# A change to a kernel

A Trainium2 kernel in Tile. Each change is traced through the code before it is run; then its result is given, and at the end why.

## The inputs

From the reference program:

~~~python
D_MODEL = 2048
BATCH = 1
SEQ = 1024
DEPTH = 1
DEC_BATCH = 1
DEC_SEQ = 256
PAST_LEN = 128
GRID_W = 64
NA_HEADS = 8
NA_HEAD_DIM = 128
NA_WIDTH = NA_HEADS * NA_HEAD_DIM
NA_WIN_ROWS = 8
NA_WIN_COLS = 16
ML_HEADS = 4
ML_HEAD_DIM = 256
ML_WIDTH = ML_HEADS * ML_HEAD_DIM
ML_CHUNK = 64
ML_CONV_W = 5
MIX_WIDTH = NA_WIDTH + ML_WIDTH
N_GATE_COLS = 2 * 2 * ML_HEADS
PROJ_COLS = 4 * NA_WIDTH + 5 * ML_WIDTH + N_GATE_COLS
RMS_EPS = 1e-6
kernel_name = 'hymba_na2d_mlstm_bidir_encoder'
_drawn_inputs = setup_inputs
def setup_inputs(seed: int = 0) -> dict:
    key = jax.random.key(seed)
    ks = jax.random.split(key, 12)
    nrm = jax.random.normal
    x_prompt = nrm(ks[0], (BATCH, SEQ, D_MODEL), jnp.float32)
    x_sample = nrm(ks[1], (DEC_BATCH, DEC_SEQ, D_MODEL), jnp.float32)
    ln_w = 1.0 + 0.02 * nrm(ks[2], (DEPTH, D_MODEL), jnp.float32)
    w_in = nrm(ks[3], (DEPTH, D_MODEL, PROJ_COLS), jnp.float32) * (D_MODEL ** -0.5)
    na_rpb = 0.1 * nrm(ks[4], (DEPTH, NA_HEADS, 2 * NA_WIN_ROWS - 1, 2 * NA_WIN_COLS - 1), jnp.float32)
    ml_conv_w = nrm(ks[5], (DEPTH, ML_CONV_W, 2 * ML_WIDTH), jnp.float32) * (ML_CONV_W ** -0.5)
    ml_conv_b = 0.02 * nrm(ks[6], (DEPTH, 2 * ML_WIDTH), jnp.float32)
    ig_b = 0.1 * nrm(ks[7], (DEPTH, 2, 1, ML_HEADS), jnp.float32)
    fg_b = jnp.linspace(3.0, 6.0, ML_HEADS, dtype=jnp.float32)[None, None, None, :] + 0.1 * nrm(ks[8], (DEPTH, 2, 1, ML_HEADS), jnp.float32)
    ml_gate_b = jnp.concatenate([ig_b, fg_b], axis=2)
    ml_norm_w = 1.0 + 0.02 * nrm(ks[9], (DEPTH, ML_WIDTH), jnp.float32)
    w_out = nrm(ks[10], (DEPTH, MIX_WIDTH, D_MODEL), jnp.float32) * (MIX_WIDTH ** -0.5)
    final_norm_w = 1.0 + 0.02 * nrm(ks[11], (D_MODEL,), jnp.float32)
    return {'x_prompt': x_prompt, 'x_sample': x_sample, 'ln_w': ln_w, 'w_in': w_in, 'na_rpb': na_rpb,
            'ml_conv_w': ml_conv_w, 'ml_conv_b': ml_conv_b, 'ml_gate_b': ml_gate_b, 'ml_norm_w': ml_norm_w,
            'w_out': w_out, 'final_norm_w': final_norm_w}
def setup_inputs(seed=0):
    import zlib
    import numpy as np
    out = dict(_drawn_inputs(seed))
    spreads = {}
    factors = {'ln_w': 6.038, 'na_rpb': 7.48, 'ml_conv_b': 8.0, 'ml_norm_w': 8.0, 'final_norm_w': 2.903}
    for name, (base, spread) in spreads.items():
        noise = np.random.default_rng([zlib.crc32(name.encode()), seed]).standard_normal(out[name].shape)
        drawn = base * np.exp(spread * noise) if base else spread * noise
        out[name] = __import__('jax').numpy.asarray(drawn.astype(out[name].dtype))
    for name, factor in factors.items():
        out[name] = (out[name] * factor).astype(out[name].dtype)
    return out
~~~

## The kernel

This version passes the check below. Parts that the changes do not touch are left out, as marked.

~~~python
from contextlib import ExitStack
import concourse.bass as bass
import concourse.tile as tile
from concourse import mybir
from concourse.masks import make_identity
from concourse._compat import with_exitstack
F32 = mybir.dt.float32
F32R = mybir.dt.float32r
AF = mybir.ActivationFunctionType
ALU = mybir.AluOpType
P = 128
D = 2048
KT = D // P
TS = 256
TP = 1024
TT = TS + TP
GA, GB = 768, 512
GSZ, GOF = (GA, GB), (0, GA)
NA_H, ML_H = 8, 4
EPS = 1e-6
NEG = -1.0e30
NCH = 56
HALF = GA // 2
NU = 8
VW, VP = 258, 272
NRA, NWS, NWT, NPC, NPO = 3, 8, 4, 5, 6
NAK = 384
KC0 = (0, 8, 24, 32)
BKIND = (0, 1, 1, 2)
BIAS_S = 6 * NAK
# ... lines 31 to 36 stand in the diff
    tc: tile.TileContext,
    xT: bass.AP,
    xtok: bass.AP,
    w_in: bass.AP,
    w_g: bass.AP,
    w_o: bass.AP,
    lnw: bass.AP,
    rpb_tab: bass.AP,
    conv_w: bass.AP,
    conv_b: bass.AP,
# ... lines 47 to 50 left out
):
    nc = tc.nc
    V, S, G, PE, DM = nc.vector, nc.scalar, nc.gpsimd, nc.tensor, nc.sync
    const = ctx.enter_context(tc.tile_pool(name="const", bufs=1))
    dram = ctx.enter_context(tc.tile_pool(name="spill", bufs=1, space=bass.MemoryType.DRAM))
    ps = ctx.enter_context(tc.tile_pool(name="ps", bufs=3, space=bass.MemoryType.PSUM))
    def f(ap):
        return ap.bitcast(F32)
    def bank(tag, name):
        return ps.tile([P, 512], F32, tag=tag, name=name, bufs=3 if tag == "pr" else 5)
    pT = [dram.tile([P, TT], F32, tag=f"pT{n}", name=f"pT{n}") for n in range(NCH)]
    vD = [dram.tile([TT, 256], F32, tag=f"vD{u}", name=f"vD{u}") for u in range(NU)]
    mixT = [dram.tile([P, TT], F32, tag=f"mx{k}", name=f"mx{k}") for k in range(KT)]
    aD = {
        s: dram.tile([ML_H, T // 256, 2, 256], F32, tag=f"aD{s}", name=f"aD{s}")
        for s, T in (("s", TS), ("p", TP))
# ... lines 67 to 72 stand in the diff
    G.memset(ones, 1.0)
    def tri(t, cm, base, fill_true):
        G.memset(t, fill_true[0])
        G.affine_select(
            out=t, in_=t, pattern=[[-cm, P]], base=base, channel_multiplier=cm,
            compare_op=ALU.is_ge, fill=fill_true[1],
        )
        return t
    mhalf = const.tile([P, 16], F32, tag="mhalf", name="mhalf")
    G.memset(mhalf, -0.5)
    lnw_sb = const.tile([P, KT], F32, tag="lnw", name="lnw_sb")
    DM.dma_start(lnw_sb, lnw)
# ... lines 85 to 87 left out
    def rsqrt_mean(out, ssum, n, count):
        G.tensor_scalar(out, ssum, 1.0 / count, EPS, op0=ALU.mult, op1=ALU.add)
        G.tensor_tensor(out, out, mhalf[:, :n], op=ALU.pow)
    def x_raw(pool, shape, tag, bufs, g, k):
        raw = pool.tile([P, shape], F32, tag=tag, name=f"xr{g}_{k}", bufs=bufs)[:, : GSZ[g]]
        DM.dma_start(raw, xT[:, k, GOF[g] : GOF[g] + GSZ[g]])
        return raw
    def x_square(g, i):
        t, q = divmod(i, 2)
        r0 = GOF[g] + t * P
        raw = wa.tile([P, 1024], F32, tag="ra", name=f"xq{g}_{i}", bufs=NRA)
        DM.dma_start(raw, xtok[r0 : r0 + P, q * 1024 : (q + 1) * 1024])
        S.activation(raw, raw, AF.Square, accum_out=ssq[g][:, t, q : q + 1])
    def x_rstd(g):
        n = GSZ[g] // P
        rc = rcs[g][:, :n]
        V.tensor_reduce(rc, ssq[g][:, :n], axis=mybir.AxisListType.X, op=ALU.add)
        rsqrt_mean(rc, rc, n, float(D))
    def x_stats(g, dgs):
        rc, rb = rcs[g], rbs[g]
        n = GSZ[g] // P // 2
        for c in range(2):
            b = bank("a", f"rsps{g}_{c}")
            dg = dgs(c)
            for t in range(n):
                ts_ = slice(t * P, (t + 1) * P)
                V.tensor_scalar(
                    dg[:, ts_], ident, rc[:, c * n + t : c * n + t + 1], None, op0=ALU.mult
                )
            PE.matmul(b[:, : n * P], ones, dg[:, : n * P], start=True, stop=True)
            V.tensor_copy(rb[:, c * n * P : (c + 1) * n * P], b[:, : n * P])
# ... lines 119 to 128 left out
    def split(hi, lo, src, scale=None):
        if scale is None:
            S.copy(hi, src)
            V.tensor_tensor(lo, src, f(hi), op=ALU.subtract)
        else:
            S.mul(hi, src, scale)
            V.scalar_tensor_tensor(lo, src, scale, f(hi), op0=ALU.mult, op1=ALU.subtract)
    def split_a(hi, lo, src):
        S.copy(hi, src)
        V.tensor_tensor(lo, src, f(hi), op=ALU.subtract)
    def out_scaled(o, src, rb, n):
        if n < KT0:
            V.scalar_tensor_tensor(o, src, float(P) ** -0.5, rb, op0=ALU.mult, op1=ALU.mult)
        else:
            V.tensor_tensor(o, src, rb, op=ALU.mult)
    r_ctx, a_ctx = ExitStack(), ExitStack()
    xr = r_ctx.enter_context(tc.tile_pool(name="xr", bufs=1, side="right"))
    xa = a_ctx.enter_context(tc.tile_pool(name="xa", bufs=1))
    wa = a_ctx.enter_context(tc.tile_pool(name="wa", bufs=2))
    xb11, xg = {}, {}
    for kk in range(8):
        xpool = xr if kk < 4 else xa
        xb11[kk] = xpool.tile([P, 2, HALF], F32R, tag=f"xb{kk}", name=f"xb{kk}")
        for g_ in range(3):
            xg[g_, kk] = xpool.tile([P, 2, 2, HALF], F32R, tag=f"xg{g_}_{kk}", name=f"xg{g_}_{kk}")
    rbs = [xa.tile([P, GA], F32, tag="rstdb0", name="rstdb0"), None]
    XSLOT = {2: (0, 0), 3: (0, 1), 6: (1, 0), 5: (1, 1), 4: (2, 0), 7: (2, 1)}
    def xop(i, kk, b_):
        if i == 1:
            return xb11[kk][:, b_]
        g_, c = XSLOT[i]
# ... lines 160 to 167 left out
    def first_tiles():
        names = ("pr", "pr", "pr", "a", "a", "a", "a", "a")
        pb = [bank(t, f"fb{j}")[:, :HALF] for j, t in enumerate(names)]
        raw = {}
        def ops(g_, kk):
            if (g_, kk) not in xg:
                xg[g_, kk] = xa.tile([P, 2, 2, HALF], F32R, tag=f"xg{g_}_{kk}", name=f"xg{g_}_{kk}")
# ... lines 175 to 190 left out
        def scale(kk, h):
# ... lines 192 to 195 left out
        def sums(kk):
# ... lines 197 to 204 left out
        for kk in range(8):
# ... lines 206 to 239 left out
            xs = {
# ... lines 241 to 254 left out
        Cn = [pc(f"fo{n}") for n in range(4)]
# ... lines 256 to 262 left out
        for kk in range(8 - LAG, 8):
# ... lines 264 to 278 left out
    def conv_taps(dst, src, ct, n, pad):
        S.activation(
            dst[:, :n], src[:, 2 - pad : 2 - pad + n], AF.Identity,
            bias=cb_sb[:, ct : ct + 1], scale=cw_sb[:, ct, 2:3],
        )
        for j in (0, 1, 3, 4):
            a = max(pad - j, 0)
            V.scalar_tensor_tensor(
                dst[:, a:n], src[:, a + j - pad : n + j - pad], cw_sb[:, ct, j : j + 1],
                dst[:, a:n], op0=ALU.mult, op1=ALU.add,
            )
            yield
        S.activation(src[:, :n], dst[:, :n], AF.Tanh, scale=0.5)
        V.scalar_tensor_tensor(
            dst[:, :n], src[:, :n], 1.0, dst[:, :n], op0=ALU.add, op1=ALU.mult
        )
    def finish_a(n1, Cn):
        nm = f"A{n1}"
        for j in range(2):
            if n1 >= NCH:
                break
            if QK0 <= n1 < OT0:
                ct = n1 - QK0 + j
                DM.dma_start(qb[ct], Cn[j][:, GA - 4 :])
                cv = pc(f"{nm}cv{j}")
                yield from conv_taps(cv, Cn[j], ct, GA - 2, 2)
                DM.dma_start(cD[ct][:, : GA - 2], cv[:, : GA - 2])
            else:
                if OT0 <= n1 < ZT0:
                    S.activation(Cn[j], Cn[j], AF.Tanh, scale=0.5)
                elif n1 >= GT0:
                    th = pc(f"{nm}th{j}")
# ... lines 311 to 325 left out
    def pair_a(n1, bg=iter(()), hook=None):
        nm = f"A{n1}"
        tags = ("pr", "pr", "pr", "a", "a", "a", "a")
        order = (1, 5, 6, 4, 7, 2, 3)
        bk = {i: bank(t, f"{nm}b{i}")[:, :HALF] for i, t in zip(order, tags)}
        Cn, C = [], []
        def scaled(q):
            out_scaled(C[q], C[q], rbs[0][:, (q % 2) * HALF : (q % 2 + 1) * HALF], n1)
        def plus(q, src, i):
            V.tensor_tensor(C[q], C[src], bk[i], op=ALU.add)
        def fold(i):
            if i == 1:
                S.copy(C[0], bk[1])
            elif i == 6:
                plus(1, 0, 6)
            elif i == 7:
# ... lines 342 to 347 left out
            elif i == 2:
                plus(0, 0, 2)
                scaled(0)
            elif i == 3:
                plus(1, 1, 3)
                scaled(1)
        for r in range(4):
            if r == 2 and hook is not None:
                hook()
            if r == 3:
                Cn += [pc(f"{nm}c{j}") for j in range(2)]
                C += [Cn[q // 2][:, (q % 2) * HALF : (q % 2 + 1) * HALF] for q in range(4)]
            raw = wa.tile([P, 1024], F32, tag="ra", name=f"{nm}r{r}", bufs=NRA)
            DM.dma_start(raw, w_in[n1 // 2, r])
            A = {(j, f_): raw[:, (2 * j + f_) * 256 :][:, :256] for j in range(2) for f_ in range(2)}
            def summed(i, x, y_, op):
                t = wa.tile([P, 256], F32, tag="wt", name=f"{nm}t{r}{i}", bufs=NWT)
                G.tensor_tensor(t, x, y_, op=op)
                return t
            src = {1: A[0, 0], 4: A[1, 1], 2: A[0, 1]}
            for i in order:
                if i == 5:
                    src[5] = summed(5, A[1, 0], A[1, 1], ALU.add)
                elif i == 6:
                    src[6] = summed(6, src[5], A[0, 0], ALU.subtract)
                elif i == 7:
# ... lines 374 to 379 stand in the diff
                    kk = 2 * r + q
                    mm_c(
                        bk[i], lambda a_: t[:, a_, q * P : (q + 1) * P],
                        lambda b_: xop(i, kk, b_), kk == 0, kk == 7,
                    )
                if r == 3:
                    fold(i)
                elif i in (5, 4, 2):
                    next(bg, None)
        for _ in bg:
            pass
        return finish_a(n1, Cn)
    def gates_a():
        raw = wa.tile([P, 1024], F32, tag="ra", name="gAw", bufs=NRA)
# ... lines 394 to 396 left out
        V.tensor_tensor(ext[0], ab[0], ab[1], op=ALU.add)
        V.tensor_scalar(ext[1], ab[0], -1.0, None, op0=ALU.mult)
        st = []
        for i, src in enumerate((*ab, *ext)):
            t = wsa(f"gAt{i}").rearrange("p h c -> p (h c)")[:, : 8 * 32 + 96]
            G.memset(f(t), 0.0)
# ... lines 403 to 406 left out
        sel = raw[0:32, 512:528]
        V.tensor_tensor(sel, ident[0:32, 0:16], ident[0:32, 16:32], op=ALU.add)
        gs = pc("gAg")
        for th, prods in enumerate((((0, 1), (1, 2)), ((2, 3), (3, 7)))):
            b = bank("a", f"gAb{th}")[:, :HALF]
            n = 0
            for w_, i in prods:
                for kk in range(8):
                    for hl_ in range(2):
                        PE.matmul(
                            b, st[w_][:, kk * 32 : kk * 32 + P], xop(i, kk, hl_),
# ... lines 418 to 420 left out
            V.tensor_copy(gs[0:32, th * HALF : (th + 1) * HALF], b[0:32])
        for tt in range(GA // P):
            b = bank("a", f"gAt{tt}")
            PE.matmul(b[:, :16], gs[0:32, tt * P : (tt + 1) * P], sel, start=True, stop=True)
# ... lines 425 to 435 left out
    w4_sb = const.tile([P, 8], F32, tag="w4", name="w4_sb")
    DM.dma_start(w4_sb, mlnw)
    V.tensor_scalar(w4_sb, w4_sb, 0.25, None, op0=ALU.mult)
    order = [4, 6]
    rest = list(range(KT0, QK0, 2)) + list(range(OT0, NCH, 2))
    for i in range(NU):
        order += [QK0 + 2 * i, NCH + 2 * i, *rest[2 * i : 2 * i + 2]]
    pools = []
    def second_pools():
        r_ctx.close()
        for name, bufs in (("wb", 2), ("xp0", 1)):
            pools.append(ctx.enter_context(tc.tile_pool(name=name, bufs=bufs, side="right")))
    bg = opening
    for i, n1 in enumerate(order):
        bg = pair_a(n1, bg, second_pools if i == len(order) - 1 else None)
# ... lines 451 to 457 left out
    for _ in bg:
        pass
    a_ctx.close()
    wb, xp0 = pools
    late = ctx.enter_context(tc.tile_pool(name="late", bufs=1))
    mask_f, mask_b = (
        tri(late.tile([P, P], F32, tag=n, name=n), cm, 0, (0.0, NEG))
        for n, cm in (("mask_f", -1), ("mask_b", 1))
    )
    xp1 = ctx.enter_context(tc.tile_pool(name="xp1", bufs=1))
    def po(name):
        return wb.tile([P, 520], F32, tag="po", name=name, bufs=NPO)
    def w_piece(src, name):
        raw = wb.tile([P, 1024], F32, tag="wraw", name=f"wr_{name}", bufs=2)
        dst = raw
        if len(src.shape) == 3:
            dst = raw.rearrange("p (j c) -> p j c", j=2)
        DM.dma_start(dst, src)
        return raw
    def w_split(raw, lo_, hi_, name):
        n = hi_ - lo_
# ... lines 479 to 484 stand in the diff
        for r in range(4):
            raw = w_piece(w_in[n1 // 2, r], f"{n1}_{r}")
            t = [w_split(raw, j * 512, j * 512 + 512, f"{n1}_{r}{j}") for j in range(2)]
            for f_ in range(2):
                for q in range(2):
                    xs = X.get(8 * f_ + 2 * r + q)
                    c = (2 * f_ + q) * P
                    first, last = r + f_ + q == 0, r == 3 and f_ == 1 and q == 1
                    for j, passes in enumerate((FORTH, FORTH[::-1])):
                        for m, (wi, xi) in enumerate(passes):
                            PE.matmul(
                                pb[j], t[j][:, wi, c : c + P], xs[xi],
                                start=first and m == 0, stop=last and m == 2,
                            )
        out = []
        for j in range(2):
            o = po(f"pco{n1}_{j}")
            if QK0 <= n1 < OT0:
                ct = n1 - QK0 + j
                DM.dma_start(o[:, 0:4], qb[ct])
                for z in (260, 518):
                    G.memset(o[:, z : z + 2], 0.0)
                out_scaled(
                    o[:, 4:].rearrange("p (s c) -> p s c", s=2)[:, :, :256],
# ... lines 509 to 519 stand in the diff
            if not late:
# ... lines 521 to 544 stand in the diff
        w = 272 if gates else 256
        nt = GB // P
        if gates:
            outs = [bank("a", f"pv{u}_{i}")[:, :w] for i in range(nt)]
        else:
            pb = [bank("pr", f"pv{u}_{i}") for i in range(nt // 2)]
            outs = [pb[t // 2][:, (t % 2) * 256 : (t % 2) * 256 + 256] for t in range(nt)]
        for r in range(4):
            raw = w_piece(w_in[NCH // 2 + u, r], f"v{u}_{r}")
            rawv = raw.rearrange("p (j f q c) -> p f q j c", j=2, f=2, q=2)
            if gates:
                graw = wb.tile([P, 2, 2, 16], F32, tag="wgr", name=f"wg{r}", bufs=2)
# ... lines 557 to 559 left out
            for f_ in range(2):
                t = wb.tile([P, 2, 544], F32R, tag="wsp", name=f"wsv_{u}_{r}_{f_}", bufs=4)
# ... lines 562 to 565 left out
                split(h2, l2, rawv[:, f_])
                if gates:
                    split(t4[:, 0, :, 256:272], t4[:, 1, :, 256:272], graw[:, f_])
                for tt in range(nt):
                    for q in range(2):
                        first, last = r + f_ + q == 0, r == 3 and f_ == 1 and q == 1
                        xh, xl = X.get(8 * f_ + 2 * r + q)
                        for m, (xs, wi) in enumerate(((xh, 0), (xh, 1), (xl, 0))):
                            PE.matmul(
                                outs[tt],
                                xs[:, tt * P : (tt + 1) * P],
                                t[:, wi, q * w : (q + 1) * w],
                                start=first and m == 0 and (gates or tt % 2 == 0),
                                stop=last and m == 2 and (gates or tt % 2 == 1),
                            )
        rc = rcs[1]
        for tt in range(nt):
            o = wb.tile([P, 256], F32, tag="vo", name=f"vo{u}_{tt}", bufs=2)
            S.mul(o, outs[tt][:, :256], rc[:, tt : tt + 1])
            r0 = GA + tt * P
            DM.dma_start(vD[u][r0 : r0 + P, :], o)
            if gates:
                V.scalar_tensor_tensor(
# ... lines 589 to 596 stand in the diff
        return ap.tile([P, 512], dt, tag="mid", name=name, bufs=6)[:, :n]
    def sml(name, n=256, dt=F32):
        return ap.tile([P, 260], dt, tag="sml", name=name, bufs=6)[:, :n]
    def na_tile(tag, shape, name, bufs, dt=F32):
        return ap.tile(shape, dt, tag=tag, name=name, bufs=bufs)
    def na_softmax(nm, qs, ks, nkeys, h, boff):
        b = bank("a", f"{nm}s")
        for i, (a_, b_) in enumerate(((0, 0), (0, 1), (1, 0))):
            PE.matmul(b[:, :nkeys], qs(a_), ks(b_), start=i == 0, stop=i == 2)
# ... lines 606 to 612 left out
        S.activation(st, st, AF.Exp, bias=sm[:, 0:1], scale=-1.0, accum_out=sm[:, 2:3])
        V.reciprocal(sm[:, 3:4], sm[:, 2:3])
        S.mul(st, st, sm[:, 3:4])
        return st
    def na_transpose(nm, st, order, dst):
        b = bank("a", f"{nm}t")
        n = len(order)
        for i, c in enumerate(order):
            PE.transpose(b[:, i * P : (i + 1) * P], st[:, c * P : (c + 1) * P], ident)
        bv = b[:, : n * P].rearrange("p (k q) -> p k q", q=P)
        S.copy(dst[0], bv)
        V.tensor_tensor(dst[1], bv, f(dst[0]), op=ALU.subtract)
    def na_sample(h):
        nm = f"nas{h}"
        qk = na_tile("nqk", [P, 4, TP], f"{nm}qk", 1, F32R)[:, :, :TS]
        for i, src in enumerate((pT[QT0 + h], pT[KT0 + h])):
            raw = na_tile("nraw", [P, 512], f"{nm}r{i}", 2)[:, :TS]
            DM.dma_start(raw, src[:, TP:])
            split(qk[:, 2 * i], qk[:, 2 * i + 1], raw)
        yield
        v = na_tile("nv", [P, 2, 512], f"{nm}v", 2, F32R)
        raw = na_tile("nraw", [P, 512], f"{nm}rv", 2)[:, :TS]
        DM.dma_start(
            raw.rearrange("p (t c) -> p t c", c=P),
            vD[h // 2][TP:, (h % 2) * P : (h % 2 + 1) * P].rearrange("(t p) c -> p t c", p=P),
        )
        split(v[:, 0, :TS], v[:, 1, :TS], raw)
        st = [
            na_softmax(
                f"{nm}_{t}", lambda a_: qk[:, a_, t * P : (t + 1) * P],
                lambda b_: qk[:, 2 + b_, :], TS, h, BIAS_S + t * TS,
# ... lines 644 to 646 left out
        yield
        pt = na_tile("npt", [P, 2, 768], f"{nm}pt", 1, F32R)
        for t in range(2):
            na_transpose(
                f"{nm}_{t}", st[t], (0, 1),
# ... lines 652 to 655 left out
            )
        yield
        b = bank("a", f"{nm}o")
        for c in range(2):
            for i, (a_, b_) in enumerate(((0, 0), (0, 1), (1, 0))):
                PE.matmul(
                    b[:, :TS], v[:, a_, c * P : (c + 1) * P], pt[:, b_, c * TS : (c + 1) * TS],
# ... lines 663 to 669 stand in the diff
        nm = f"nap{h}"
        hd = {}
        def setup():
            t = na_tile("nqk", [P, 4, TP], f"{nm}qk", 1, F32R)
            q, k = ([t[:, 2 * i + z] for z in range(2)] for i in range(2))
            for half in range(2):
                cs = slice(half * 512, half * 512 + 512)
                for w_, t, src in (("q", q, pT[QT0 + h]), ("k", k, pT[KT0 + h])):
                    raw = na_tile("nraw", [P, 512], f"{nm}{w_}r{half}", 2)
                    DM.dma_start(raw, src[:, cs])
                    if w_ == "q":
                        d = [
                            x_[:, cs].rearrange("p (b r c) -> p r b c", b=4, c=16) for x_ in t
                        ]
                        split(*d, raw.rearrange("p (r b c) -> p r b c", b=4, c=16))
# ... lines 685 to 691 stand in the diff
            q, k = hd["q"], hd["k"]
            n2 = f"{nm}_{c4}"
            kc = KC0[c4]
            kv = [x_.rearrange("p (r c) -> p r c", c=64) for x_ in k]
            v = na_tile("nv", [P, 2, 512], f"{n2}v", 2, F32R)
            raw = na_tile("nraw", [P, 512], f"{n2}vr", 2)
            vs = vD[h // 2][:TP, (h % 2) * P : (h % 2 + 1) * P].rearrange("(r c) d -> r c d", c=64)
            for m in range(4):
                DM.dma_start(raw[:, m * P : (m + 1) * P], vs[4 * m : 4 * m + 4, kc : kc + 32, :])
            st = [
                na_softmax(
                    f"{n2}_{rh}",
# ... lines 704 to 709 left out
            yield
            split(v[:, 0], v[:, 1], raw)
            pt = na_tile("npt", [P, 2, 768], f"{n2}pt", 1, F32R)
            for rh in range(2):
                na_transpose(
                    f"{n2}_{rh}", st[rh], ((1, 2, 0), (0, 1, 2))[rh],
# ... lines 716 to 720 left out
            yield
            b = bank("a", f"{n2}o")
            b2 = b.rearrange("p (z c) -> p z c", z=2)
            ends = ((0, 0), (P, 3))
            for o, m in ends:
                PE.matmul(
                    b2[:, :, o : o + P], v[:, 0, m * P : (m + 1) * P],
                    pt[:, :, 512 + o : 512 + o + P], start=m == 0, stop=False,
                    skip_group_check=True,
                )
            osum = na_tile("nst", [P, NAK], f"{n2}os", 3)[:, :256]
            S.copy(osum, b[:, 256:])
            for j, m in enumerate((1, 2)):
                for a_, b_ in ((0, 0), (0, 1), (1, 0)):
                    PE.matmul(
                        b[:, :256], v[:, a_, m * P : (m + 1) * P],
                        pt[:, b_, j * 256 : (j + 1) * 256], start=False, stop=False,
                        skip_group_check=True,
                    )
            for o, m in ends:
                PE.matmul(
                    b[:, o : o + P], v[:, 1, m * P : (m + 1) * P],
                    pt[:, 0, 512 + o : 512 + o + P], start=False, stop=m == 3,
                    skip_group_check=True,
                )
            V.tensor_tensor(osum, osum, b[:, :256], op=ALU.add)
# ... lines 747 to 757 stand in the diff
        yield setup()
# ... lines 759 to 765 stand in the diff
        ]
    def ml_gates(sq, tris):
        nt, t0 = (2, 8) if sq == "s" else (8, 0)
        T = nt * P
        nm = f"mg{sq}"
# ... lines 771 to 779 stand in the diff
        )
        mL = e
        V.scalar_tensor_tensor(e, fg, -1.0, fg, op0=ALU.mult, op1=ALU.max)
        S.activation(e, e, AF.Exp, scale=-1.0)
        S.activation(e, e, AF.Ln, bias=1.0)
        V.tensor_scalar(lf, fg, 0.0, None, op0=ALU.min)
        V.tensor_tensor(lf, lf, e, op=ALU.subtract)
        b = bank("a", f"{nm}tri")
        n8 = nt * 8
        lf2 = lf.rearrange("p t c -> p (t c)")
        for i, m in enumerate((*tris, ones)):
            PE.matmul(b[:, i * n8 : (i + 1) * n8], m, lf2, start=True, stop=True)
        bv = b[:, : 5 * n8].rearrange("p (i t c) -> p i t c", i=5, c=8)
        V.tensor_copy(PL[:, :, 0:4], bv[:, 0, :, 0:4])
        V.tensor_copy(PL[:, :, 4:8], bv[:, 1, :, 4:8])
        V.tensor_copy(EX[:, :, 0:4], bv[:, 2, :, 0:4])
        V.tensor_copy(EX[:, :, 4:8], bv[:, 3, :, 4:8])
        V.tensor_copy(tot, bv[:, 4])
# ... lines 798 to 804 stand in the diff
                b = bank("a", f"{nm}{w_}{c}")
                cn = min(4, nt - c)
                for t in range(cn):
                    PE.transpose(b[0:8, t * P : (t + 1) * P], src[:, c + t, :], ident)
                V.tensor_copy(r[:, c * P : (c + cn) * P], b[0:8, : cn * P])
            rows.append(r[:, :T])
        b = bank("a", f"{nm}mc")
        for d in range(2):
            mr = rma[d][:, :T]
# ... lines 814 to 819 left out
            for t in range(nt):
                PE.transpose(
# ... lines 822 to 827 left out
        S.activation(em, mc, AF.Exp, scale=-1.0)
        V.tensor_tensor(a1, PL, mc, op=ALU.subtract)
        r = rfi[0]
        for c in range(0, nt, 4):
            b = bank("a", f"{nm}a{c}")
            cn = min(4, nt - c)
            for t in range(cn):
                PE.transpose(b[0:8, t * P : (t + 1) * P], a1[:, c + t, :], ident)
            V.tensor_copy(r[:, c * P : (c + cn) * P], b[0:8, : cn * P])
        for d in range(2):
            DM.dma_start(
                aD[sq][:, :, d, :], r[d * 4 : d * 4 + 4, :T].rearrange("h (j c) -> h j c", c=256)
            )
        if nt == 2:
# ... lines 842 to 852 stand in the diff
                compare_op=ALU.is_ge, fill=0.0,
            )
            PE.matmul(b[:, i * n8 : (i + 1) * n8], sel, mc2, start=True, stop=True)
            V.tensor_copy(dst, b[:, i * n8 : (i + 1) * n8].rearrange("p (t c) -> p t c", c=8))
        V.tensor_copy(ei, a1)
        V.tensor_copy(w, bo)
        G.memset(so, 0.0)
        def add(dst, x, y_, op=ALU.add):
            V.tensor_tensor(dst, x, y_, op=op)
        nc_ = nt // 2
        for J in range(nc_):
# ... lines 864 to 868 left out
            for t in (t0_, t1_):
# ... lines 870 to 873 left out
                add(w[:, t, F], w[:, t, F], mL[:, t1_, F], ALU.subtract)
                add(w[:, t, B], w[:, t, B], mF[:, t0_, B], ALU.subtract)
            if 0 < J < nc_ - 1:
                add(so[:, J, :], tot[:, t0_, :], tot[:, t1_, :])
                add(so[:, J, F], so[:, J, F], mL[:, t0_ - 1, F])
                add(so[:, J, F], so[:, J, F], mL[:, t1_, F], ALU.subtract)
                add(so[:, J, B], so[:, J, B], mF[:, t1_ + 1, B])
                add(so[:, J, B], so[:, J, B], mF[:, t0_, B], ALU.subtract)
        for t in (ei, w, so):
            S.activation(t, t, AF.Exp)
        V.tensor_scalar(w, w, 0.5 / 16.0, None, op0=ALU.mult)
        return em, bd, bo, ei, w, so
    def ml_units(sq, h, gates):
        T, off = (TS, TP) if sq == "s" else (TP, 0)
        nc_ = T // 256
        nm = f"ml{sq}{h}"
        em, bd, bo, ei, w, so = gates
        def load_c(name, base, J):
            cv = mid(f"{name}cv", 512).rearrange("p (a c) -> p a c", a=2)
            c0 = off + J * 256
            for dt in range(2):
                DM.dma_start(cv[:, dt, :], cD[base + dt][:, c0 : c0 + 256])
            return cv
# ... lines 897 to 918 left out
        def state_unit(J):
            n1 = f"{nm}a{J}"
            cv = load_c(n1, 8 + 2 * h, J)
# ... lines 922 to 933 left out
            for d in range(2):
# ... lines 935 to 940 left out
                for st in range(2):
                    src, sc = tb[:, st * 256 : (st + 1) * 256], w[:, 2 * J + st, hc : hc + 1]
# ... lines 943 to 963 left out
        def out_unit(J):
            n2 = f"{nm}_{J}"
            c0 = off + J * 256
# ... lines 967 to 983 left out
            for st in range(2):
# ... lines 985 to 991 left out
                for d in range(2):
# ... lines 993 to 1001 left out
                    if st == d:
                        os_ = slice((1 - st) * P, (2 - st) * P)
# ... lines 1004 to 1023 left out
            for d in range(2):
                hc = d * 4 + h
                inter = J != (0, nc_ - 1)[d]
                for e in range(2):
                    if inter:
                        C = Cf if d == 0 else Cr
# ... lines 1030 to 1036 left out
                        S.mul(x, b[:, :VW], ei[:, 2 * J + e, hc : hc + 1])
                    b = bank("a", f"{n2}acc{d}{e}")
# ... lines 1039 to 1049 left out
            hs = mid(f"{n2}hs", 512).rearrange("p (h c) -> p h c", h=2)
            r = ap.tile([P, 8], F32, tag="smr", name=f"{n2}r", bufs=4)
            for e in range(2):
                for d in range(2):
# ... lines 1054 to 1059 left out
                    V.scalar_tensor_tensor(
                        r[:, c : c + 1], acc[d, e][:, 256:257], -1.0, r[:, c : c + 1],
                        op0=ALU.mult, op1=ALU.max,
                    )
                    V.reciprocal(r[:, c : c + 1], r[:, c : c + 1])
                S.mul(hs[:, e, :], acc[0, e][:, :256], r[:, e * 2 : e * 2 + 1])
                V.scalar_tensor_tensor(
                    hs[:, e, :], acc[1, e][:, :256], r[:, e * 2 + 1 : e * 2 + 2], hs[:, e, :],
                    op0=ALU.mult, op1=ALU.add,
                )
                jk = sml(f"{n2}jk{e}")
                S.activation(jk, hs[:, e, :], AF.Square, accum_out=r[:, 4 + e : 5 + e])
            rsqrt_mean(r[:, 6:8], r[:, 4:6], 2, 256.0)
            yield
            tp = bank("a", f"{n2}tp")
            for e in range(2):
                V.tensor_scalar(hs[:, e, :], hs[:, e, :], r[:, 6 + e : 7 + e], None, op0=ALU.mult)
                for et in range(2):
                    PE.transpose(
                        tp[:, et * 256 + e * P : et * 256 + (e + 1) * P],
                        hs[:, e, et * P : (et + 1) * P], ident,
# ... lines 1081 to 1087 stand in the diff
                    o_ = sml(f"{n2}or{et}")[:, :na]
                    DM.dma_start(o_, pT[OT0 + ch][:, c0 : c0 + na])
                    DM.dma_start(zn, pT[ZT0 + ch][:, c0 : c0 + na])
                    V.scalar_tensor_tensor(zn, o_, 1.0, zn, op0=ALU.add, op1=ALU.mult)
                    V.scalar_tensor_tensor(
                        zn, tp[:, et * 256 : et * 256 + na], w4_sb[:, ch : ch + 1], zn,
                        op0=ALU.mult, op1=ALU.mult,
                    )
                if na < 256:
                    S.copy(z_[:, na:], tp[:, et * 256 + na : (et + 1) * 256])
                DM.dma_start(mixT[8 + ch][:, c0 : c0 + 256], z_)
            yield
        if nc_ > 1:
            for J in range(nc_ - 1, -1, -1):
                yield state_unit(J)
        for J in range(nc_):
            yield out_unit(J)
    class LazyX:
        def __init__(self):
            self.t = {}
        def get(self, k):
            if k not in self.t:
                self.t[k] = x_split(x_raw(wb, 520, "po", NPO, 1, k), k, 1)
            return self.t[k]
    def run(*streams):
        active = [[] for _ in streams]
        streams = [list(u) for u in streams]
        with tc.high_priority():
            while any(streams) or any(active):
                for todo, act in zip(streams, active):
                    if todo:
                        act.append(todo.pop(0))
                    for u_ in reversed(list(act)):
                        if next(u_, "end") == "end":
# ... lines 1122 to 1148 stand in the diff
    yD = [dram.tile([P, 1024], F32, tag=f"yD{t}", name=f"yD{t}") for t in range(TT // P)]
    XTAGS = [(xp0 if k in XFIRST else xp1, f"x{z}{k}") for k in range(KT) for z in "hl"]
    def xslot(i, name, dt=F32):
        pool, tag = XTAGS[i]
        return pool.tile([P, GB], dt, tag=tag, name=name)
    def mix_block(kh, th, kk):
        t = mp.tile([P, TH], F32, tag=f"mb{kh}{th}{kk}", name=f"mb{kh}{th}{kk}")
        DM.dma_start(t, mixT[8 * kh + kk][:, th * TH : (th + 1) * TH])
# ... lines 1157 to 1166 left out
    def w_block(kh, nb, kk, name):
        raw = po(f"wb_{name}")[:, :512]
        DM.dma_start(raw, w_o[nb, :, (8 * kh + kk) * 512 : (8 * kh + kk + 1) * 512])
        return raw
    def w_pure(kh, nb, kk, name):
        k = 8 * kh + kk
        if kk % 2 == 0:
            src = w_o[nb, :, k * 512 : (k + 2) * 512]
            pair_of["n"] = pair_of.get("n", -1) + 1
# ... lines 1176 to 1183 left out
        V.tensor_tensor(t, x, y_, op=op)
        return t
    def operands(p, i, kk):
        nm = f"{p}_{i}_{kk}"
        n0, n1 = 2 * p, 2 * p + 1
# ... lines 1189 to 1217 left out
    def y_add(p, q, tt, bk, op=ALU.add):
        V.tensor_tensor(Y[p, q, tt], Y[p, q, tt], bk, op=op)
    def y_init(p, q):
        th, nh = divmod(q, 2)
# ... lines 1222 to 1225 left out
    def y_done(p, q, tt):
        th, nh = divmod(q, 2)
        t, c = th * NT + tt, 2 * p + nh
        jk = mp.tile([P, 512], F32, tag="jk", name=f"jk{p}_{q}_{tt}", bufs=1)
        S.activation(jk, Y[p, q, tt], AF.Square, accum_out=ss[t][:, c : c + 1])
# ... lines 1231 to 1245 left out
        V.tensor_reduce(rs, ss[t], axis=mybir.AxisListType.X, op=ALU.add)
# ... lines 1247 to 1257 left out
    def product(p, i, bk, first, each):
        held = []
        tail = (p, i) == (1, 2)
        def mms(tt, kk, m, w, last):
            for j, (wi, xi) in enumerate(((1, 0), (0, 0), (0, 1))[:: 1 if tt % 2 else -1]):
                PE.matmul(
                    bk[tt], m[xi][:, tt * P : (tt + 1) * P], w[wi],
                    start=first and kk == 0 and j == 0, stop=last and j == 2,
                    skip_group_check=True,
                )
        for kk in range(8):
# ... lines 1269 to 1281 left out
                t = wb.tile([P, 2, 544], F32R, tag="wsp", name=f"wo_{nm}", bufs=4)
# ... lines 1283 to 1299 left out
    for p in range(2):
# ... lines 1301 to 1309 left out
        def c11_second():
            if p == 0:
                y_init(p, 0)
            bk = p_banks(p, 0)
# ... lines 1314 to 1319 left out
        bk = p_banks(p, 1)
# ... lines 1321 to 1323 left out
        ch = p_banks(p, 2)
        product(p, 1, ch, True, reads(ch, (0, ALU.add), done=0 if p == 0 else None))
        y_init(p, 2)
        product(p, 6, ch, False, reads(ch, (1, ALU.add)))
        product(p, 7, ch, False, reads(ch, (2, ALU.add), (3, ALU.add), done=3))
        bk = p_banks(p, 3)
        product(p, 4, bk, True, reads(bk, (2, SUB), done=2, fin=1))
        bk = p_banks(p, 4)
        product(p, 3, bk, True, reads(bk, (1, ALU.add), done=1))
        if p:
            c11_second()
def _layout(inputs):
# ... lines 1336 to 1338 left out
    xT = np.ascontiguousarray(x.reshape(TT, KT, P).transpose(2, 1, 0))
# ... lines 1340 to 1346 left out
    ch = np.concatenate([cols[n] for n in ("q", "k", "g", "qk", "mo", "mz", "v", "mv")], axis=1)
    nb = NCH + 2 * NU
    w_in = np.ascontiguousarray(
# ... lines 1350 to 1360 left out
    def table(qr, qc, kr, kc, rows):
        wr = min(8, rows)
        rs = np.clip(qr - wr // 2, 0, rows - wr)[:, None]
        cs = np.clip(qc - 8, 0, 48)[:, None]
# ... lines 1365 to 1368 left out
    kk = np.arange(NAK)
# ... lines 1370 to 1373 left out
    kk = np.arange(TS)
# ... lines 1375 to 1412 left out
~~~

## The check

Each version is built for the chip and then run in the instruction-level simulator with its race detector on. The run must end, and the outputs must be finite and agree with the reference within bounds. A version can fail by a data race, a semaphore race, a deadlock, NaN or inf, wrong values, a read of memory that it has not written, or a refusal by the build. The simulator fills memory that was never written with NaN and refuses most reads of bytes that still belong to an earlier tile. Tile gives a tile its slot at its first write; tiles of one tag take their slots in the order in which the code first writes them, while other ready work may be reordered; a deadlock over slots is found when the kernel is built. The race detector takes semaphore waits and drains, with what follows from them, as order. Queue order serves between TensorE's matmuls and transposes, except in the row-tile case below; on another engine it does not order a compute instruction's write after an earlier compute instruction's read, whatever the distance. It also counts as data races, when nothing orders them, two engines on one PSUM bank and 32-partition quadrant, reads included; two matmuls from different row tiles of one tiling mode into one bank and quadrant; and two Pool instructions in which different Q7 cores both read or both write the same 16 partitions, the cores being counted from each operand's start partition. A wait on an engine's compute instruction covers its earlier compute instructions. Most reads of SBUF or PSUM bytes last written under another tensor's name are refused, padding included.

## Change 1, to the kernel above

~~~diff
--- before.py
+++ after.py
@@ -31,6 +31,11 @@
 LAG = 2
 XFIRST = (0, 1, 8, 9, 2, 3, 10, 11, 4, 5)
 QT0, KT0, GT0, QK0, OT0, ZT0 = 0, 8, 16, 24, 40, 48
+SECOND = (
+    GT0, QK0 + 8, GT0 + 2, QK0, QT0, KT0, GT0 + 4, OT0, GT0 + 6, ZT0, OT0 + 2, ZT0 + 2,
+)
+LATE = (4, 6)
+SUMS = (6, 5, 7, 3)
 @with_exitstack
 def kernel_body(
     ctx: ExitStack,
@@ -67,6 +72,10 @@
     }
     cD = [dram.tile([P, TT], F32, tag=f"cD{n}", name=f"cD{n}") for n in range(16)]
     qb = [dram.tile([P, 4], F32, tag=f"qb{n}", name=f"qb{n}") for n in range(16)]
+    sD = {
+        (n, i): dram.tile([P, 1024], F32, tag=f"sD{n}_{i}", name=f"sD{n}_{i}")
+        for n in SECOND for i in SUMS
+    }
     ident = const.tile([P, P], F32, tag="ident", name="ident")
     make_identity(nc, ident)
     ones = const.tile([P, P], F32, tag="ones", name="ones")
@@ -374,6 +383,8 @@
                     src[7] = summed(7, A[0, 0], A[1, 0], ALU.subtract)
                 elif i == 3:
                     src[3] = summed(3, A[0, 1], src[6], ALU.subtract)
+                if n1 in SECOND and i in SUMS:
+                    DM.dma_start(sD[n1, i][:, r * 256 : (r + 1) * 256], src[i])
                 t = wsa(f"{nm}s{r}{i}")
                 split_a(t[:, 0], t[:, 1], src[i])
                 for q in range(2):
@@ -479,6 +490,11 @@
         t = wb.tile([P, 2, 544], F32R, tag="wsp", name=f"ws_{name}", bufs=4)
         split(t[:, 0, :n], t[:, 1, :n], raw[:, lo_:hi_])
         return t
+    def conv_b(o, ct):
+        cv = po(f"pcv{ct}")
+        yield from conv_taps(cv, o, ct, 516, 0)
+        DM.dma_start(cD[ct][:, GA - 2 : TP], cv[:, 0:258])
+        DM.dma_start(cD[ct][:, TP:], cv[:, 260:516])
     FORTH = ((0, 1), (0, 0), (1, 0))
     def proj_pair(n1, X, late=False):
         pb = [bank("pr", f"pc{n1}_{j}") for j in range(2)]
@@ -509,11 +525,8 @@
                     pb[j].rearrange("p (s c) -> p s c", s=2),
                     rbs[1].rearrange("p (s c) -> p s c", s=2), n1,
                 )
-                cv = po(f"pcv{n1}_{j}")
-                for _ in conv_taps(cv, o, ct, 516, 0):
+                for _ in conv_b(o, ct):
                     pass
-                DM.dma_start(cD[ct][:, GA - 2 : TP], cv[:, 0:258])
-                DM.dma_start(cD[ct][:, TP:], cv[:, 260:516])
                 continue
             o = o[:, :GB]
             out_scaled(o, pb[j], rbs[1], n1)
@@ -521,24 +534,18 @@
                 DM.dma_start(pT[n1 + j][:, GA:], o)
             out.append(o)
         return out
-    def late_gate(n1, k0, X):
-        os_ = None
-        if k0 >= 8:
-            os_ = proj_pair(n1, X, True)
-            for o_ in os_:
-                S.activation(o_, o_, AF.Tanh, scale=0.5)
-            n1 += ZT0 - OT0
-        for j, z_ in enumerate(proj_pair(n1, X, True)):
-            k = k0 + j
+    def late_gate(ch, X):
+        os_ = proj_pair(OT0 + ch, X, True)
+        for o_ in os_:
+            S.activation(o_, o_, AF.Tanh, scale=0.5)
+        for j, z_ in enumerate(proj_pair(ZT0 + ch, X, True)):
+            k = 8 + ch + j
             th = po(f"lt{k}")[:, :GB]
             S.activation(th, z_, AF.Tanh, scale=0.5)
             V.scalar_tensor_tensor(z_, th, 1.0, z_, op0=ALU.add, op1=ALU.mult)
-            sc = 0.5
-            if k >= 8:
-                V.scalar_tensor_tensor(z_, os_[j], 1.0, z_, op0=ALU.add, op1=ALU.mult)
-                sc = w4_sb[:, k - 8 : k - 7]
+            V.scalar_tensor_tensor(z_, os_[j], 1.0, z_, op0=ALU.add, op1=ALU.mult)
             DM.dma_start(th, mixT[k][:, GA:])
-            V.scalar_tensor_tensor(z_, th, sc, z_, op0=ALU.mult, op1=ALU.mult)
+            V.scalar_tensor_tensor(z_, th, w4_sb[:, k - 8 : k - 7], z_, op0=ALU.mult, op1=ALU.mult)
             DM.dma_start(mixT[k][:, GA:], z_)
     def proj_v(u, X):
         gates = u == NA_H // 2
@@ -589,8 +596,6 @@
                     gt[:, GA // P + tt, :], outs[tt][:, 256:272], rc[:, tt : tt + 1], gb_sb,
                     op0=ALU.mult, op1=ALU.add,
                 )
-    att_ctx = ExitStack()
-    ap = att_ctx.enter_context(tc.tile_pool(name="att", bufs=2))
     def hf(name):
         return ap.tile([P, 4 * VP], F32R, tag="hf", name=name, bufs=8)
     def mid(name, n=512, dt=F32):
@@ -663,7 +668,8 @@
                     start=c == 0 and i == 0, stop=c == 1 and i == 2,
                 )
         o = na_tile("nst", [P, NAK], f"{nm}ot", 3)[:, :TS]
-        S.copy(o, b[:, :TS])
+        DM.dma_start(o, pT[GT0 + h][:, TP:])
+        V.scalar_tensor_tensor(o, b[:, :TS], 0.5, o, op0=ALU.mult, op1=ALU.mult)
         DM.dma_start(mixT[h][:, TP:], o)
         yield
     def na_prompt(h):
@@ -685,7 +691,7 @@
                     else:
                         split(t[0][:, cs], t[1][:, cs], raw)
             o = na_tile("not", [P, TP], f"{nm}o", 1)
-            DM.dma_start(o[:, :GA], pT[GT0 + h][:, :GA])
+            DM.dma_start(o, pT[GT0 + h][:, :TP])
             hd["q"], hd["k"], hd["o"] = q, k, o
             yield
         def block(c4):
@@ -747,11 +753,9 @@
             ov = hd["o"].rearrange("p (r c) -> p r c", c=64)
             bv = osum.rearrange("p (r c) -> p r c", c=16)
             cs = slice(c4 * 16, c4 * 16 + 16)
-            ng = GA // 64
             V.scalar_tensor_tensor(
-                ov[:, :ng, cs], bv[:, :ng], 0.5, ov[:, :ng, cs], op0=ALU.mult, op1=ALU.mult
+                ov[:, :, cs], bv, 0.5, ov[:, :, cs], op0=ALU.mult, op1=ALU.mult
             )
-            S.copy(ov[:, ng:, cs], bv[:, ng:])
             if c4 == 3:
                 DM.dma_start(mixT[h][:, :TP], hd["o"])
             yield
@@ -759,7 +763,7 @@
         for c4 in range(4):
             yield block(c4)
     def ml_tris():
-        t = mid("tris")
+        t = xs2.tile([P, 512], F32, tag="gm", name="tris", bufs=2)
         return [
             tri(t[:, i * P : (i + 1) * P], cm, base, (1.0, 0.0))
             for i, (cm, base) in enumerate(((-1, 0), (1, 0), (1, -1), (-1, -1)))
@@ -771,9 +775,9 @@
         ig = gt[:, t0 : t0 + nt, 0:8]
         fg = gt[:, t0 : t0 + nt, 8:16]
         def sm(name):
-            return ap.tile([P, nt, 8], F32, tag=f"{nm}{name}", name=f"{nm}{name}", bufs=1)
+            return late.tile([P, nt, 8], F32, tag=f"{nm}{name}", name=f"{nm}{name}")
         bd, bo, em = (sm(n) for n in ("bd", "bo", "em"))
-        tmp = mid(f"{nm}tmp")
+        tmp = xs2.tile([P, 512], F32, tag="gm", name=f"{nm}tmp", bufs=2)
         lf, e, PL, EX, tot, mc, a1, mF = (
             tmp[:, i * nt * 8 : (i + 1) * nt * 8].rearrange("p (t c) -> p t c", c=8)
             for i in range(8)
@@ -798,7 +802,10 @@
         V.tensor_tensor(bd, ig, PL, op=ALU.subtract)
         V.tensor_tensor(bo, ig, EX, op=ALU.add)
         rows = []
-        rfi, rma = ([f(hf(f"{nm}r{w_}{i}"))[0:8, :TP] for i in range(2)] for w_ in "im")
+        rfi, rma = (
+            [xs2.tile([8, TP], F32, tag="gr", name=f"{nm}r{w_}{i}", bufs=4) for i in range(2)]
+            for w_ in "im"
+        )
         for r_, (w_, src) in enumerate((("f", lf), ("i", ig))):
             r = rfi[r_]
             for c in range(0, nt, 4):
@@ -842,11 +849,11 @@
             return em, bd, bo, None, None, None
         F, B = slice(0, 4), slice(4, 8)
         ei, w = (sm(n) for n in ("ei", "w"))
-        so = ap.tile([P, nt // 2, 8], F32, tag=f"{nm}so", name=f"{nm}so", bufs=1)
+        so = late.tile([P, nt // 2, 8], F32, tag=f"{nm}so", name=f"{nm}so")
         b = bank("a", f"{nm}mp")
         mc2 = mc.rearrange("p t c -> p (t c)")
         for i, (base, cm, dst) in enumerate(((1 - P, 1, mL), (0, -1, mF))):
-            sel = mid(f"{nm}sel{i}", P)
+            sel = po(f"{nm}sel{i}")[:, :P]
             G.memset(sel, 1.0)
             G.affine_select(
                 out=sel, in_=sel, pattern=[[0, P]], base=base, channel_multiplier=cm,
@@ -1081,7 +1088,7 @@
                     )
             for et in range(2):
                 ch = 2 * h + et
-                na = min(max(GA - c0, 0), 256)
+                na = min(max(GA - c0, 0), 256) if 2 * h in LATE else 256
                 z_ = sml(f"{n2}zr{et}")
                 zn = z_[:, :na]
                 if na:
@@ -1122,27 +1129,138 @@
                             act.remove(u_)
     X = LazyX()
     rbs[1] = late.tile([P, GB], F32, tag="rstdb1", name="rstdb1")
+    s_ctx, att_ctx = ExitStack(), ExitStack()
+    xs2 = s_ctx.enter_context(tc.tile_pool(name="xs2", bufs=1))
+    sums = {}
+    def operand_sums():
+        for kk in range(8):
+            raw = xs2.tile([P, 2, 512], F32, tag="raw2", name=f"xq2_{kk}", bufs=3)
+            for h in range(2):
+                DM.dma_start(raw[:, h], xT[:, kk + 8 * h, GA:])
+                S.mul(raw[:, h], raw[:, h], lnw_sb[:, kk + 8 * h : kk + 8 * h + 1])
+            a, b, c, d = (raw[:, h, t * 256 : (t + 1) * 256] for h in range(2) for t in range(2))
+            V.tensor_tensor(d, d, b, op=ALU.subtract)
+            V.tensor_tensor(b, b, a, op=ALU.subtract)
+            V.tensor_tensor(a, d, a, op=ALU.add)
+            V.tensor_tensor(c, c, a, op=ALU.subtract)
+            for h in range(2):
+                t = xs2.tile([P, 2, 512], F32R, tag=f"s{h}{kk}", name=f"xs{h}_{kk}")
+                split(t[:, 0], t[:, 1], raw[:, h])
+                sums[h, kk] = t
+    XS2 = {1: (0, 0), 2: (8, 0), 3: (8, 1)}
+    XS3 = {6: (0, 0), 5: (0, 1), 4: (1, 0), 7: (1, 1)}
+    BLOCK = {1: 0, 2: 1, 4: 3}
+    def pair_s(n1, tag, bg):
+        nm = f"S{n1}"
+        bx, by, bz = (bank(tag, f"{nm}b{i}")[:, :256] for i in "xyz")
+        conv = QK0 <= n1 < OT0
+        off = (4, 262) if conv else (0, 256)
+        Cn = [po(f"{nm}c{j}") for j in range(2)]
+        c0, c1, c2, c3 = (Cn[j][:, o : o + 256] for j in range(2) for o in off)
+        steps = (
+            (1, bx, True), (2, by, True), (6, bx, False), (5, bz, True), (7, bx, False),
+            (3, bz, False), (4, bx, False),
+        )
+        for s_, (i, bk, first) in enumerate(steps):
+            raw = xs2.tile([P, 1024], F32, tag="raw2", name=f"{nm}r{i}", bufs=3)
+            if i in BLOCK:
+                DM.dma_start(
+                    raw.rearrange("p (r c) -> p r c", r=4),
+                    w_in[n1 // 2].rearrange("r p c -> p r c")[
+                        :, :, BLOCK[i] * 256 : (BLOCK[i] + 1) * 256
+                    ],
+                )
+            else:
+                DM.dma_start(raw, sD[n1, i])
+            for q in range(2):
+                pool = (wb, xs2)[q]
+                t = pool.tile([P, 2, 544], F32R, tag="wsp", name=f"{nm}s{i}{q}", bufs=(4, 3)[q])
+                split(t[:, 0, :512], t[:, 1, :512], raw[:, q * 512 : (q + 1) * 512])
+                for k in range(4):
+                    kk = 4 * q + k
+                    if i in XS2:
+                        f_, c = XS2[i]
+                        xs = [z[:, c * 256 : (c + 1) * 256] for z in X.get(kk + f_)]
+                    else:
+                        g_, c = XS3[i]
+                        xs = [sums[g_, kk][:, z, c * 256 : (c + 1) * 256] for z in range(2)]
+                    for m, (wi, xi) in enumerate(FORTH):
+                        PE.matmul(
+                            bk, t[:, wi, k * P : (k + 1) * P], xs[xi],
+                            start=first and kk == 0 and m == 0, stop=kk == 7 and m == 2,
+                            skip_group_check=True,
+                        )
+            if i == 1:
+                S.copy(c0, bx)
+            elif i == 2:
+                V.tensor_tensor(c0, c0, by, op=ALU.add)
+            elif i == 6:
+                S.copy(c1, bx)
+            elif i == 5:
+                S.copy(c2, bz)
+            elif i == 7:
+                V.tensor_tensor(c3, bx, c2, op=ALU.add)
+            elif i == 3:
+                V.tensor_tensor(c1, c1, bz, op=ALU.add)
+            if s_ % 2:
+                next(bg, None)
+        for _ in bg:
+            pass
+        rb = [rbs[1][:, c * 256 : (c + 1) * 256] for c in range(2)]
+        out_scaled(c2, bx, rb[0], n1)
+        out_scaled(c3, c3, rb[1], n1)
+        if conv:
+            out_scaled(c0, c0, rb[0], n1)
+            out_scaled(c1, c1, rb[1], n1)
+        else:
+            out_scaled(Cn[0][:, :GB], Cn[0][:, :GB], rbs[1], n1)
+        return finish_s(n1, Cn)
+    def finish_s(n1, Cn):
+        for j, o in enumerate(Cn):
+            if QK0 <= n1 < OT0:
+                ct = n1 - QK0 + j
+                DM.dma_start(o[:, 0:4], qb[ct])
+                for z in (260, 518):
+                    G.memset(o[:, z : z + 2], 0.0)
+                yield from conv_b(o, ct)
+                continue
+            o = o[:, :GB]
+            if OT0 <= n1 < ZT0:
+                S.activation(o, o, AF.Tanh, scale=0.5)
+            elif n1 >= GT0:
+                th = po(f"S{n1}th{j}")[:, :GB]
+                S.activation(th, o, AF.Tanh, scale=0.5)
+                V.scalar_tensor_tensor(o, th, 1.0, o, op0=ALU.add, op1=ALU.mult)
+            DM.dma_start(pT[n1 + j][:, GA:], o)
+            yield
+    proj_v(4, X)
+    x_stats(1, lambda c: po(f"xdg1_{c}")[:, :256])
+    with tc.high_priority():
+        tris = ml_tris()
+        gates = {sq: ml_gates(sq, tris) for sq in ("p", "s")}
+    proj_v(0, X)
+    operand_sums()
+    bg = iter(())
+    for i, n in enumerate(SECOND):
+        bg = pair_s(n, ("pr", "a")[i % 2], bg)
+    for _ in bg:
+        pass
+    s_ctx.close()
+    ap = att_ctx.enter_context(tc.tile_pool(name="att", bufs=2))
     for i in range(ML_H):
-        proj_v(4 + i, X)
-        if i == 0:
-            x_stats(1, lambda c: mid(f"xdg1_{c}", 256))
-        for n in (QK0 + 8 + 2 * i, QK0 + 2 * i):
-            proj_pair(n, X)
-        if i == 0:
-            with tc.high_priority():
-                tris = ml_tris()
-                gates = {sq: ml_gates(sq, tris) for sq in ("p", "s")}
-        proj_v(i, X)
-        for n in (QT0 + 2 * i, KT0 + 2 * i):
-            proj_pair(n, X)
+        if i:
+            proj_v(4 + i, X)
+            for n in (QK0 + 8 + 2 * i, QK0 + 2 * i):
+                proj_pair(n, X)
+            proj_v(i, X)
+            for n in (QT0 + 2 * i, KT0 + 2 * i):
+                proj_pair(n, X)
         run(
             [u for sq in ("s", "p") for u in ml_units(sq, i, gates[sq])],
             [u for h in (2 * i, 2 * i + 1) for u in (na_sample(h), *na_prompt(h))],
         )
-    for ch in range(0, 8, 2):
-        late_gate(OT0 + ch, 8 + ch, X)
-    for h in range(0, NA_H, 2):
-        late_gate(GT0 + h, h, X)
+    for ch in LATE:
+        late_gate(ch, X)
     att_ctx.close()
     mp = ctx.enter_context(tc.tile_pool(name="mp", bufs=1))
     TH, NT = TT // 2, TT // P // 2
~~~

### Trace

1. The diff, in its order:
   - Constants `SECOND` (16, 32, 18, 24, 0, 8, 20, 40, 22, 48, 42, 50), `LATE` and `SUMS`.
   - `sD`: 12 × 4 DRAM tiles [128, 1024].
   - `pair_a`: DMA of `src[i]` into `sD[n1, i]`, 256 columns per r.
   - `conv_b` is factored out of `proj_pair`; `late_gate` is cut to output/z gates only.
   - The `att` pool opens later; `na_sample` and `na_prompt` read gates over all tokens, and so does `out_unit` for heads 0 and 1.
   - `ml_tris` and `ml_gates` use tags gm (2), gr (4), `late` and po.
   - New pool xs2 with `operand_sums`, `pair_s`, `finish_s`; the driver loop is reordered.

2. Does xs2 fit? Bytes per partition in xs2: raw2 3 × 4096 = 12288; s tags 16 × 4096 = 65536; wsp 3 × 4352 = 13056; gm 4096; gr 16384; total 111360. wb: po 12480, wraw 8192, wgr 512, wsp 17408, vo 2048, total 40640. The 32 x tags of 2048 give 65536. `late`: masks 1024, rstdb1 2048, gate tiles about 1600. Sum about 222,200, plus const.
   The passing group-A phase holds xr 4 × 21504 = 86016, xa 86016 + 3072, ra 12288, wt 4096, eight split tiles (2048 each, read from `t[:, a_, q * P ...]` and the name NWS), and five pc tiles of at least 3072. That is at least 223,232 plus the same const (w4 included). The Trainium skill's SBUF page gives 224 KiB active (229,376 bytes) and about 208 KiB after descriptor scratch; the passing sum already exceeds the latter. The xs2 phase is at least about 1 KB below the group-A phase, with padding unseen, so no overflow follows from printed numbers.

3. gm: three tiles in two slots. `tris` is written first, `tmp` of "p" second, `tmp` of "s" third. `tris` is needed by both calls, but everything "p" returns now lives in `late` (`sm(...)`, `so`), so "p"'s `tmp` is free when its own instructions end, and none of those needs the "s" `tmp`. gr: four rows per call, four slots, the first call's readers all earlier. `sel` in po is written by `G.memset` before the matmul reads it.

4. Is the Winograd algebra right? `operand_sums` with a=X00, b=X01, c=X10, d=X11: d becomes X11−X01 (T3), b becomes X01−X00 (T1), a becomes T3+X00 (T2), c becomes X10−T2 (−T4). `XS3` takes 6→T2, 5→T1, 4→−T4, 7→T3.
   In `pair_a` the sums are 5 = A10+A11, 6 = that − A00, 7 = A00−A10, 3 = A01 − sum 6.
   `pair_s`: bx = P1 (copied to c0), c0 += P2, bx += P6 (c1), bz = P5 (c2), bx += P7 and c3 = bx + c2, bz += P3 and c1 += bz, bx += P4·(−1) gives c2. These are C11, C12, C22, C21. Values are right provided the operands are.

5. Weight offsets: a block load places k-tile kk = 2r+q at column 256r + 128q = 128·kk; `t` takes 512·q and `k * P`, kk = 4q+k, the same place. The `sD` writes at `r * 256 : (r + 1) * 256` agree. Blocks 0, 1, 3 are (j,f) = (0,0), (0,1), (1,1), matching `A`.

6. PSUM: each pair takes three banks of "pr" (3) or "a" (5) in alternation. `start` is true only on the first matmul in bx (i=1), by (i=2) and bz (i=5); later products accumulate where bits stay set. One group per bank, so no `first_mm` clears another's bits. Reads of bx between products are ordinary tile dependencies.

7. po, six slots: the first writes go new Cn[0] (i=1), old cv0 (s_=1), new Cn[1] (i=5), old cv1 (drain). With old Cn's two, that is six live at most, each release resting on earlier code. `X.get` adds none, since `proj_v(4, X)` has loaded all sixteen k. Conv padding: `off` (4, 262), qb into 0:4, memsets at 260 and 518 cover all 520 columns read by taps `j : 516 + j`.

8. For each new name, who writes before the first read? `pair_s` does `DM.dma_start(raw, sD[n1, i])` for i in 6, 5, 7, 3 and every n1 in `SECOND`. The only write printed in the diff is in `pair_a`, under `if n1 in SECOND and i in SUMS`. So each member must pass through `pair_a`.
   `order = [4, 6]`; `rest` is range(8, 24, 2) and range(40, 56, 2); the loop adds `QK0 + 2 * i` (24..38) and `NCH + 2 * i` (56..70). Members 16, 18, 20, 22, 8, 32, 24, 40, 42, 48, 50 all occur. Member `QT0` = 0 does not.

9. Is pair 0 handled elsewhere? `order` also omits 2. `first_tiles` has eight banks fb0..fb7 of 384 columns and `Cn = [pc(f"fo{n}") for n in range(4)]`: four column tiles in two halves, which are tiles 0..3, pairs 0 and 2. Its body is mostly left out, but it lies in kernel lines 168–278 and no hunk falls there, so it cannot name `sD`, which this diff introduces. Lines 451–457 are also left out and untouched; a call to `pair_a(0)` there would repeat finished work, though those lines cannot be read.

10. Following it: in the `SECOND` loop at index 4, n1 = 0 with tag "pr". Step i=1 loads block 0 from `w_in` and works, i=2 likewise, then i=6 loads `sD[0, 6]`, a DRAM tile with no writer anywhere. i = 5, 7, 3 do the same. No later line closes this; `proj_pair(QT0 + 2 * i)` is skipped at i=0, so the results would feed heads 0 and 1 of q.

11. Remaining places. Heads 0 and 1 of the mLSTM read gates ch 0..3 from pT 40..43 and 48..51, all in `SECOND`; heads 2 and 3 keep `na` limited to GA columns and `LATE` 4, 6 finishes them. `na_prompt` reads gates 16..23 over 1024 columns, and those from GA on are written by `finish_s` before `run`. Closing xs2 before att opens passes that space to new tiles, ordered by Tile's releases.

12. Weighing: space, slots, PSUM and algebra hold on the printed lines. One fault is certain on every schedule: four tiles `sD[0, 6/5/7/3]` are read with no write, because column pair 0 goes through `first_tiles` rather than `pair_a`. The forecast is a refused read of never-written memory. If the read were allowed instead, the NaN fill would spread into q of heads 0 and 1, a second face of the same fault.

Verdict before the run: it reads memory that it has not written, or goes out of bounds (chance of passing: 5 in 100).

### Result

The version produced NaN or inf.

~~~text
NonfiniteError: sD0_6_193 has 131072 nan elements, 100%
~~~

## Trying a fix

Steps 8 to 10 found it: `sD0_6` is `sD[0, 6]`, unwritten because `order` omits pair 0; 128 × 1024 gives the 131072 NaN elements. `QT0` must leave `SECOND`, with its second-group columns projected directly; it is the only member missing from `order`.

~~~diff
--- before.py
+++ after.py
@@ -33,5 +33,5 @@
 QT0, KT0, GT0, QK0, OT0, ZT0 = 0, 8, 16, 24, 40, 48
 SECOND = (
-    GT0, QK0 + 8, GT0 + 2, QK0, QT0, KT0, GT0 + 4, OT0, GT0 + 6, ZT0, OT0 + 2, ZT0 + 2,
+    GT0, QK0 + 8, GT0 + 2, QK0, KT0, GT0 + 4, OT0, GT0 + 6, ZT0, OT0 + 2, ZT0 + 2,
 )
 LATE = (4, 6)
@@ -1240,4 +1240,5 @@
         gates = {sq: ml_gates(sq, tris) for sq in ("p", "s")}
     proj_v(0, X)
+    proj_pair(QT0, X)
     operand_sums()
     bg = iter(())
~~~

Every remaining member of `SECOND` passes through `pair_a`, so all 44 `sD` tiles are written. `proj_pair(QT0, X)` reads only `w_in` and loaded `X`, scales by the q factor and writes `pT[0]` and `pT[1]` before `run`. It adds no tags: two "pr" banks and two po tiles are released before the first `pair_s`, and the remaining eleven pairs still alternate banks. The main risk is a fault in `pair_s` or later that NaN hid. Chance of passing: 77 in 100.

The patched version passed the check.

The patched version passes the simulator's check and was not run on a chip. The patch cures the fault but gives up seven-product work for pair 0's second group. "`QT0` must leave `SECOND`" is too strong: storing pair 0's four sums before `pair_s` would also serve. "reads only `w_in` and loaded `X`" omits `rbs[1]`, read by `out_scaled`. "released before the first `pair_s`" is not assured: a third "pr" bank and four po slots remain free.

## Why change 1 failed

The deciding rule comes from the code and the check's NaN fill: a tile needs a writer before its first read. Before the change the second group was safe because `proj_pair` formed the second group of every pair now in `SECOND`, `QT0` included, straight from `w_in`, with no stored sum between two passes.

A chip would be harmed (not run): whatever bytes lay in that DRAM would enter q of heads 0 and 1.

The trace in hindsight. Step 8 decided the case by comparing `SECOND` with `order`, and step 10 named the first bad load. Step 12's forecast of "a refused read of never-written memory" holds in substance and is off only in form: the run reported NaN in the tile. Step 9 rested on left-out lines of `first_tiles`, though the unchanged lines cannot name `sD`. The patched version keeps the xs2, po, gm, gr and bank schemes, so the doubts of steps 2, 3, 6 and 7 are settled for the simulator.

To carry over. When a change stores intermediates in one pass for a later pass to load, compare the list that the loader walks with the list that the storing function really receives, including items that a separate opening routine handles.
